# A change to a kernel

A Trainium2 kernel in raw Bass. Each change is traced through the code before it is run; then its result is given, and at the end why.

## The inputs

From the reference program:

~~~python
D_MODEL = 1024
BATCH = 1
SEQ = 256
DEPTH = 1
DEC_BATCH = 8
DEC_SEQ = 8
PAST_LEN = 2048
PAGE_SIZE = 128
D_MIX = D_MODEL
CONV_W = D_MIX // 2
CONV_GROUPS = 8
CONV_K = 3
LRU_W = D_MIX - CONV_W
LRU_HEADS = 8
LRU_HEAD_DIM = LRU_W // LRU_HEADS
LRU_CONV_K = 4
LRU_C = 8.0
N_EXPERTS = 32
TOP_K = 4
D_FF = D_MODEL
SWIGLU_LIMIT = 7.0
SWIGLU_ALPHA = 1.702
MOE_BLOCK = 128
LN_EPS = 1e-5
RMS_EPS = 1e-6
DEEPNORM_ALPHA = (2.0 * DEPTH) ** 0.25
DEEPNORM_BETA = (8.0 * DEPTH) ** -0.25
IN_COLS = 3 * CONV_W + 2 * LRU_W
kernel_name = "hybrid_conv_rglru_moe_decoder_step"
~~~

The reference program's inputs, by name, type and shape:

~~~text
x_prompt: float32 [1, 256, 1024]
x_sample: float32 [8, 8, 1024]
state_conv_a: float32 [1, 8, 2, 512]
state_conv_b: float32 [1, 8, 3, 512]
state_lru_h: float32 [1, 8, 512]
w_in: float32 [1, 1024, 2560]
conv_a_w: float32 [1, 3, 512]
conv_b_w: float32 [1, 4, 512]
conv_b_b: float32 [1, 512]
lru_wa: float32 [1, 8, 64, 64]
lru_ba: float32 [1, 512]
lru_wi: float32 [1, 8, 64, 64]
lru_bi: float32 [1, 512]
lru_lambda: float32 [1, 512]
gn_a: float32 [1, 512]
gn_b: float32 [1, 512]
w_out: float32 [1, 1024, 1024]
ln1_g: float32 [1, 1024]
ln1_b: float32 [1, 1024]
router_w: float32 [1, 1024, 32]
router_b: float32 [1, 32]
exp_w_gate: float32 [1, 32, 1024, 1024]
exp_b_gate: float32 [1, 32, 1024]
exp_w_up: float32 [1, 32, 1024, 1024]
exp_b_up: float32 [1, 32, 1024]
exp_w_down: float32 [1, 32, 1024, 1024]
exp_b_down: float32 [1, 32, 1024]
ln2_g: float32 [1, 1024]
ln2_b: float32 [1, 1024]
~~~

## The kernel

This version passes the check below. Parts that the changes do not touch are left out, as marked.

~~~python
import itertools
import math
from contextlib import ExitStack
import concourse.bass as bass
from concourse import mybir
P = 128
D = 1024
CH = D // P
SEQ = 256
NB, DS = 8, 8
T = SEQ + NB * DS
TILES = [(0, 128), (128, 128), (256, 64)]
CW = 512
CT = CW // P
HIST = 3
SEG = HIST + DS
S0 = HIST + SEQ
FW = S0 + NB * SEG
OW = FW - HIST
NE, TOPK = 32, 4
UT = 64
MAXU = NE + T * TOPK // UT
TABW = MAXU + 2
HALF = D // 2
SLOTW = 4 * D
NSLOT = 6
ALPHA = 2.0 ** 0.25
LIMIT, SWISH = 7.0, 1.702
LN_EPS, RMS_EPS = 1e-5, 1e-6
BELOW, TAKEN = -3e38, 3e38
X1_SHARES = (1, 2, 1)
LRU_C = 8.0
GELU_A, GELU_B = 0.044715, math.sqrt(2.0 / math.pi)
ROW_WA, ROW_WB, ROW_CB, ROW_BA, ROW_BI, ROW_LAM, ROW_GA, ROW_GB = 0, 3, 7, 8, 9, 10, 11, 12
ROW_SA, ROW_SB, ROW_H0, ROW_LG, ROW_LB, ROWS = 13, 29, 53, 61, 63, 65
CHAN = 68
OUT_PA, OUT_PB, OUT_PH, OUT_SA, OUT_SB, OUT_SH, OUTS = 0, 2, 5, 6, 22, 46, 54
IN_GROUPS = [(3, 3), (4, 4), (2, 5), (0, 3), (1, 4)]
LRU_BANKS = [(4, 5), (6, 1), (0, 0)]
CONV_BANKS = [(2, 3), (4, 5), (0, 0)]
LOGIT_BANKS = [1, 4, 3]
CONST_COL = UT
SUM_BANKS = [(5, 6), (7, 4), (2, 2)]
PRIOR = [0, 0, 0, 3, 2, 2]
FIRST_BANKS = (4, 5, 6, 7)
NORM_ORDER = (0, 2, 1)
GI = 4 + 128
BIAS_AFTER = 20
EARLY, LATE, LATER_BY = slice(2, 10), slice(10, 18), 8
LOOP_END = 28
DIRECT = 2
FIRST_PIECES = [(0, 0, 1), (0, 1, 2), (1, 0, 2)]
def hybrid_layer(nc, a):
    fp32, bf16 = mybir.dt.float32, mybir.dt.bfloat16
    i32, u32 = mybir.dt.int32, mybir.dt.uint32
    ALU, ACT, AX = mybir.AluOpType, mybir.ActivationFunctionType, mybir.AxisListType
    with ExitStack() as ctx:
        def sb(name, shape, dt=fp32):
            return ctx.enter_context(nc.sbuf_tensor(name, shape, dt))
        def sem(name):
            return ctx.enter_context(nc.semaphore(name))
# ... lines 62 to 96 left out
        AREA = 4 * SLOTW
        area = sb("area", [P, AREA])
        at = [0]
        def carve(parts, *dims):
            n = math.prod(dims)
            v = area[0:parts, at[0]:at[0] + n]
            at[0] += n
            assert at[0] <= AREA, at[0]
            return v if len(dims) == 1 else v.rearrange("p (a b) -> p a b", b=dims[1])
        xl_pad = carve(P, CT, FW)
        cv_pad = carve(P, CT, FW)
        xc = carve(P, CT, OW)
        decay = carve(P, CT, OW)
        drive = carve(P, CT, OW)
        mult = carve(P, CT, OW)
        gate_c = carve(P, CT, T)
        gl = carve(P, CT, T)
        tmp = carve(P, CT, OW)
        conv_a = mult
        conv_gained = drive
        plain_a = decay
        params = carve(ROWS, CW)
        chan = carve(P, CT, CHAN)
        lam8 = carve(P, 2, CT)
        small = carve(P, 8, CT)
        wa_bd = carve(P, CT, P)
        wi_bd = carve(P, CT, P)
        sq_sum = carve(P, 2, T)
        mixT = sb("mixT", [P, CH, T])
        rms = sb("rms", [P, 6])[:, :]
        states = sb("states", [P, CT, 64])[:, :, :]
        pads = [area[:, i * SLOTW:(i + 1) * SLOTW] for i in range(4)] + [late_pad[:, :]]
        result = area[:, 0:3 * D].rearrange("p (t n) -> p t n", n=D)
        ln2_g, ln2_b = (area[:, SLOTW + i * D:SLOTW + (i + 1) * D] for i in range(2))
        pair_g, pair_b = (area[:, SLOTW + 2 * D + i * HALF:SLOTW + 2 * D + (i + 1) * HALF] for i in range(2))
        unit_area = sb("unit_area", [P, 4 * HALF])
        place = sb("place", [P, 3, NE])[:, :, :]
        gate_of = sb("gate_of", [P, 3, NE])[:, :, :]
        gates_T = ln_b[:, HALF + HALF // 2:HALF + HALF // 2 + P + UT]
        down_bias = ln_b[:, 0:HALF]
        y_least = ln_b[:, HALF:HALF + HALF // 2].bitcast(bf16)
        area, AREA = unit_area, 4 * HALF
        at[0] = 0
# ... lines 140 to 165 left out
        rests = [unit_area[:, 0:D], unit_area[:, D:2 * D]]
        xT_flat = xT[:, :, :].rearrange("p c t -> p (c t)")
        mixT_flat = mixT[:, :, :].rearrange("p c t -> p (c t)")
        x_parts = [xT_flat[:, k * HALF:(k + 1) * HALF].bitcast(bf16) for k in range(5)] + \
            [mixT_flat[:, k * HALF:(k + 1) * HALF].bitcast(bf16) for k in range(3)]
        x_rows = mixT_flat[:, 3 * HALF:4 * HALF]
        xTu = mixT_flat[:, 4 * HALF:5 * HALF]
        states_out = mixT_flat[0:OUTS, 0:CW]
        bias_raw = mixT_flat[0:3 * NE, 0:2 * D].rearrange("p (m n) -> p m n", m=2)
        chosen = sb("chosen", [P, 3, NE], bf16)
        expert_at = sb("expert_at", [1, NE], i32)
        gate_part = sb("gate_part", [P, 3])
        bank = [ctx.enter_context(nc.psum_tensor(f"bank{i}", [P, 512], fp32)) for i in range(8)]
        S = {n: sem(n) for n in (
            "params_in gatew_in router_in ln1_in ln2_in "
            "ident_ok four_ok consts_ok pads_ok bd_zero hist_ok "
            "xt_psum xt_dve xt_act chan_psum chan_ok lam_dve lam_act lam_ok "
            "proj_done xl_ok gl_ok c_ok bank_dve plain_ok xc_ok gates_psum sig_ok gelu_in gelu_t ath_ok one_m mult_ok "
            "x_scaled h_ok sqb_ok rmsb_psum rmsb_in rmsb_ok yb_ok conv_ok gained_ok squared sqa_ok rmsa_psum rmsa_in rmsa_ok "
            "cv_ok states_ok states_psum states_sb states_dma "
            "lru_psum lru_left out_psum resid_ok chunks_used var_ok rstd_ok shift_ok norm_ok "
            "x1t_psum x1t_act part_psum part_ok logit_psum top_ok exp_ok chosen_ok rank_psum "
            "expert_col_ok expert_psum tab_ok bias_in bias_split gu_bias_used down_bias_in gates_T_psum gates_T_ok "
            "hi_ok rest_ok mid_ok low_zero parts_ok "
            "sel_ok "
            "gate_done gate_free up_done up_free sig_done glu_ok hid_ok banks_open "
            "member_ok gathered rows_ok xu_psum xu_ok hu_psum hu_ok y_done y_ok "
            "gate_slot_ok y_hi_ok y_rest_ok y_mid_ok gate_ident_ok gated_ok spread_psum spread_ok seeded combined "
            "ln2_centred ln2_var ln2_rstd ln2_scaled out_dma dve_step act_step pool_step sp_step").split()}
        slot_loaded = [sem(f"slot_loaded{i}") for i in range(NSLOT)]
        pad_loaded = [sem(f"pad_loaded{i}") for i in range(NSLOT)]
# ... lines 197 to 207 left out
        def slot_src(s, e):
            m = experts[s // 2]
            rows = m[e, (s % 2) * HALF:(s % 2 + 1) * HALF, :] if isinstance(e, int) else \
                m[bass.ds(e, 1), (s % 2) * HALF:(s % 2 + 1) * HALF, :].rearrange("o k n -> (o k) n")
            return rows.rearrange("(p c) n -> p (c n)", p=P)
        def pad_of(e, s):
            return pads[(NSLOT * (e - 1) + s - DIRECT) % len(pads)]
        def slot(s):
            return ring[:, s, :].rearrange("p (c n) -> p c n", n=D)
        def logits(t):
            return bank[LOGIT_BANKS[t]][:, 0:NE + 8 - TOPK]
        def sum_bank(t, h_):
            b = bank[SUM_BANKS[t][h_]]
            return b[:, :] if t < 2 else b[UT * h_:UT * h_ + UT, :]
        def sample_cols(v_, j):
            w_ = v_[:, j, S0:OW]
            return bass.AP(tensor=w_.tensor, offset=w_.offset, ap=[w_.ap[0], (SEG, NB), (1, DS)])
        @block.sync
        def _(sp):
            for t, (t0, n) in enumerate(TILES):
                src = a["x_prompt"][0, t0:t0 + n, :] if t < 2 else a["x_sample"].rearrange("b s d -> (b s) d")
                sp.dma_start(x[0:n, t, :], src).then_inc(x_in[t], 16)
            for i, (g, s) in enumerate(IN_GROUPS[:3]):
                group = ring[:, s, :].rearrange("p (c n) -> p c n", n=CW)
                if i == 0:
                    for c in range(CH):
                        sp.dma_start(group[:, c, :], w_in_v[:, c, g * CW:(g + 1) * CW])\
                            .then_inc(arrived[c] if c < CH - 1 else slot_loaded[s], 16)
                    continue
                if i == 1:
                    sp.wait_ge(S["params_in"], 16 * 13)
                sp.dma_start(group, w_in_v[:, :, g * CW:(g + 1) * CW]).then_inc(slot_loaded[s], 16)
            sp.wait_ge(S["bd_zero"], 1)
            for dst, name in ((wa_bd, "lru_wa"), (wi_bd, "lru_wi")):
                for odd in range(2):
                    sp.dma_start(dst[64 * odd:64 * odd + 64, :, 64 * odd:64 * odd + 64],
                                 a[name][0].rearrange("(j two) i o -> two i j o", two=2)[odd])\
                        .then_inc(S["gatew_in"], 16)
            for i in range(3):
                for m in range(2):
                    sp.dma_start(bias_raw[i * NE:(i + 1) * NE, m, :], biases[m]).then_inc(S["bias_in"], 16)
            for s in range(3):
                sp.dma_start(ring[:, s, :], slot_src(s, 0)).then_inc(slot_loaded[s], 16)
            sp.dma_start(router_w[:, :, :], a["router_w"][0].rearrange("(c p) e -> p c e", p=P))\
                .then_inc(S["router_in"], 16)
            sp.dma_start(router_b[:, :], a["router_b"].partition_broadcast(P).rearrange("p o n -> p (o n)"))\
                .then_inc(S["router_in"], 16)
            for v, name in ((ln_g, "ln1_g"), (ln_b, "ln1_b")):
                sp.dma_start(v[:, :], a[name].partition_broadcast(P).rearrange("p o n -> p (o n)"))\
                    .then_inc(S["ln1_in"], 16)
            for i, (g, s) in enumerate(IN_GROUPS[3:]):
# ... lines 259 to 277 left out
            for name, col, n in (("prompt_conv_a", OUT_PA, 2), ("prompt_conv_b", OUT_PB, 3),
# ... lines 279 to 282 left out
                if "conv" in name:
                    dst = dst.rearrange("b k c -> (b k) c")
                sp.dma_start(dst, states_out[col:col + n, :]).then_inc(S["states_dma"], 16)
            for t in range(3):
                sp.wait_ge(x1_ok[t], X1_SHARES[t])
            for g in range(4):
                h_ = g % 2
                sp.dma_start(down_bias[g * NE:(g + 1) * NE, :], a["exp_b_down"][0][:, h_ * HALF:(h_ + 1) * HALF])\
                    .then_inc(S["down_bias_in"], 16)
            def pad_load(s, e, dst, expert):
                if s < NSLOT - 1:
                    sp.wait_ge(slot_loaded[s + 1], e * 16 + 16 * PRIOR[s + 1])
                else:
                    sp.wait_ge(slot_loaded[0], e * 16 + 16)
                sp.sem_inc(S["sp_step"], 1)
                sp.dma_start(dst, slot_src(s, expert)).then_inc(pad_loaded[s], 16)
            sp.wait_ge(S["tab_ok"], 1)
            used = sp.value_load(units_through[0:1, 0:1], min_val=1, max_val=MAXU)
# ... lines 301 to 354 left out
            for t, (t0, n) in enumerate(TILES):
                for h_ in range(2):
# ... lines 357 to 360 left out
                    src = result[:, t, cols] if t < 2 else result[UT * h_:UT * h_ + UT, 2, 0:HALF]
                    sp.dma_start(dst, src).then_inc(S["out_dma"], 16)
            sp.wait_ge(S["out_dma"], 96)
            sp.wait_ge(S["states_dma"], 96)
        @block.gpsimd
        def _(pool):
            g = nc.gpsimd
            step = [0]
            def settle(ins):
                step[0] += 1
                ins.then_inc(S["pool_step"], 1)
                pool.wait_ge(S["pool_step"], step[0])
            settle(g.memset(ident[:, :], 0.0))
            g.affine_select(out=ident[:, :], in_=ident[:, :], compare_op=ALU.not_equal, fill=1.0, base=0,
                            pattern=[[-1, P]], channel_multiplier=1).then_inc(S["ident_ok"], 1)
            pool.wait_ge(S["ident_ok"], 1)
            settle(g.memset(gate_and_ident[:, :, :], 0.0))
            g.tensor_copy(gate_and_ident[:, :, 4:], ident[:, :].unsqueeze(1).to_broadcast([P, 3, P]))\
                .then_inc(S["gate_ident_ok"], 1)
            g.memset(gate_parts[:, :, :, :], 0.0).then_inc(S["gate_ident_ok"], 1)
            g.memset(ones[:, :], 1.0).then_inc(S["consts_ok"], 1)
            settle(g.memset(ones_bf[:, :], 1.0))
            g.affine_select(out=earlier_bf[:, :], in_=ones_bf[:, :], compare_op=ALU.is_gt, fill=0.0, base=0,
                            pattern=[[1, P]], channel_multiplier=-1).then_inc(S["consts_ok"], 1)
            pool.wait_ge(S["consts_ok"], 2)
            g.tensor_copy(earlier_twice[:, :, :], earlier_bf[0:UT, 0:UT].unsqueeze(1).to_broadcast([UT, 2, UT]))
            settle(g.iota(iota_i[:, :], pattern=[[1, P]], base=0, channel_multiplier=0))
            g.tensor_copy(iota_e[:, :], iota_i[:, 0:NE]).then_inc(S["consts_ok"], 1)
            g.tensor_copy(iota_s[:, :], iota_i[:, 0:UT]).then_inc(S["consts_ok"], 1)
            g.tensor_scalar(unit_steps[:, :], iota_i[:, 1:T // UT], UT, None, ALU.mult).then_inc(S["consts_ok"], 1)
            pool.wait_ge(S["consts_ok"], 5)
            settle(g.iota(iota_i[:, 0:TABW], pattern=[[UT, TABW]], base=1, channel_multiplier=0))
            settle(g.tensor_copy(unit_base[:, :], iota_i[:, 0:TABW]))
            settle(g.iota(iota_i[:, 0:1], pattern=[[1, 1]], base=1, channel_multiplier=1))
            g.tensor_copy(part_1[:, :], iota_i[:, 0:1]).then_inc(S["consts_ok"], 1)
            pool.wait_ge(S["chan_ok"], 1)
            samples = slice(S0, FW)
            for j in range(CT):
                last = g.tensor_copy(
                    xl_pad[:, j, samples].rearrange("p (b s) -> p b s", s=SEG)[:, :, 0:3],
                    chan[:, j, ROW_SB:ROW_SB + 3 * NB].rearrange("p (b k) -> p b k", k=3))
                last = g.tensor_copy(
                    cv_pad[:, j, samples].rearrange("p (b s) -> p b s", s=SEG)[:, :, 1:3],
                    chan[:, j, ROW_SA:ROW_SA + 2 * NB].rearrange("p (b k) -> p b k", k=2))
                last.then_inc(S["hist_ok"], 1)
            def put(col, n, src):
                return g.tensor_copy(states[:, :, col:col + n], src)
            def put_samples(j, col, n, src, first_col):
                return g.tensor_copy(
                    states[:, j, col:col + n * NB].rearrange("p (b k) -> p b k", k=n),
                    src.rearrange("p (b s) -> p b s", s=SEG)[:, :, first_col:first_col + n])
            pool.wait_ge(S["xl_ok"], CT)
            put(OUT_PB, 3, xl_pad[:, :, S0 - 3:S0])
            for j in range(CT):
                put_samples(j, OUT_SB, 3, xl_pad[:, j, samples], SEG - 3)
            pool.wait_ge(S["h_ok"], 1)
            put(OUT_PH, 1, xc[:, :, SEQ - 1:SEQ])
            for j in range(CT):
                g.tensor_copy(states[:, j, OUT_SH:OUT_SH + NB], xc[:, j, S0 + DS - 1:OW:SEG])
            pool.wait_ge(S["cv_ok"], 4 * 2)
            put(OUT_PA, 2, cv_pad[:, :, S0 - 2:S0])
            for j in range(CT):
                last = put_samples(j, OUT_SA, 2, cv_pad[:, j, samples], SEG - 2)
            last.then_inc(S["states_ok"], 1)
            pool.wait_ge(S["ln1_in"], 32)
            pool.wait_ge(S["norm_ok"], 1)
            pool.wait_ge(x1_ok[0], 1)
            settle(g.tensor_tensor(x[0:UT, 2, :], x[0:UT, 2, :], ln_g[0:UT, :], ALU.mult))
            g.tensor_tensor(x[0:UT, 2, :], x[0:UT, 2, :], ln_b[0:UT, :], ALU.add).then_inc(x1_ok[2], 1)
            pool.wait_ge(x1_ok[2], 1)
            pool.wait_ge(S["norm_ok"], 2)
            settle(g.tensor_tensor(x[:, 1, 0:HALF], x[:, 1, 0:HALF], ln_g[:, 0:HALF], ALU.mult))
            g.tensor_tensor(x[:, 1, 0:HALF], x[:, 1, 0:HALF], ln_b[:, 0:HALF], ALU.add).then_inc(x1_ok[1], 1)
            pool.wait_ge(x1_ok[1], 2)
            pool.wait_ge(S["out_psum"], 4)
            g.memset(x_parts[7][UT:P, :], 0.0).then_inc(S["low_zero"], 1)
            pool.wait_ge(S["tab_ok"], 1)
            pool.wait_ge(S["parts_ok"], 3)
            pool.wait_ge(S["low_zero"], 1)
            def move_pads(e, before, src, slots=range(NSLOT)):
                used = pool.value_load(units_through[0:1, before], min_val=1, max_val=MAXU)
                freed = (half_used[0], S["gate_done"], half_used[1], S["up_done"], half_used[2], S["y_done"])
                for s in slots:
                    pool.wait_ge(pad_loaded[s], (e - (s < DIRECT)) * 16)
                    pool.wait_ge(freed[s], used)
                    pool.sem_inc(S["pool_step"], 1)
                    if s > slots[0] or s == 0:
                        before_it = (s - 1) % NSLOT
                        pool.wait_ge(slot_loaded[before_it], (e - (s == 0)) * 16 + 16 * (PRIOR[before_it] + 1))
                        pool.sem_inc(S["pool_step"], 1)
                    for c in range(3):
                        g.tensor_copy(ring[:, s, c * D:(c + 1) * D], src(s)[:, c * D:(c + 1) * D])
                    g.tensor_copy(ring[:, s, 3 * D:], src(s)[:, 3 * D:]).then_inc(slot_loaded[s], 16)
            move_pads(1, slice(0, 1), lambda s: pad_of(1, s), range(DIRECT, NSLOT))
            move_pads(2, slice(1, 2), lambda s: pad_of(2, s))
# ... lines 456 to 458 left out
            for last in range(LOOP_END, NE - 2):
                move_pads(last, slice(last - 1, last), lambda s, last=last: pad_of(last, s))
            pool.wait_ge(S["ln2_in"], 96)
            for t in range(2):
                for h_ in range(2):
                    cols = slice(h_ * HALF, (h_ + 1) * HALF)
                    pool.wait_ge(S["ln2_scaled"], 2 * t + h_ + 1)
                    g.tensor_tensor(result[:, t, cols], result[:, t, cols], ln2_b[:, cols], ALU.add)\
                        .then_inc(ln2_ok[t], 1)
        @block.scalar
        def _(act):
            s_ = nc.scalar
            step = [0]
            def settle(ins):
                step[0] += 1
                ins.then_inc(S["act_step"], 1)
                act.wait_ge(S["act_step"], step[0])
            for row, name, n in ((ROW_WA, "conv_a_w", 3), (ROW_WB, "conv_b_w", 4)):
                act.dma_start(params[row:row + n, :], a[name][0]).then_inc(S["params_in"], 16)
            for row, name in ((ROW_CB, "conv_b_b"), (ROW_BA, "lru_ba"), (ROW_BI, "lru_bi"), (ROW_LAM, "lru_lambda"),
                              (ROW_GA, "gn_a"), (ROW_GB, "gn_b")):
                act.dma_start(params[row:row + 1, :], a[name]).then_inc(S["params_in"], 16)
# ... lines 481 to 496 left out
            act.wait_ge(S["lam_dve"], 1)
            s_.activation(small[:, 1, :], small[:, 0, :], ACT.Exp, scale=-1.0).then_inc(S["lam_act"], 1)
            act.wait_ge(S["lam_dve"], 2)
            s_.activation(small[:, 3, :], small[:, 2, :], ACT.Ln).then_inc(S["lam_act"], 1)
            for j in range(CT):
                act.wait_ge(S["proj_done"], j + 1)
                s_.copy(xl_pad[:, j, HIST:S0], bank[FIRST_BANKS[j]][:, 0:SEQ])
                s_.copy(xl_pad[:, j, S0:FW].rearrange("p (b s) -> p b s", s=SEG)[:, :, HIST:SEG],
                        bank[FIRST_BANKS[j]][:, SEQ:T].rearrange("p (b s) -> p b s", s=DS)).then_inc(S["xl_ok"], 1)
            for j in range(CT):
                act.wait_ge(S["proj_done"], CT + j + 1)
                s_.copy(gl[:, j, :], bank[j][:, 0:T]).then_inc(S["gl_ok"], 1)
            def gate_sigmoids(j):
                act.wait_ge(S["gates_psum"], j + 1)
                s_.activation(decay[:, j, :], bank[4][:, 0:OW], ACT.Sigmoid, bias=chan[:, j, ROW_BA:ROW_BA + 1])
                s_.activation(drive[:, j, :], bank[5][:, 0:OW], ACT.Sigmoid, bias=chan[:, j, ROW_BI:ROW_BI + 1])\
                    .then_inc(S["sig_ok"], 1)
            for j in range(CT):
                act.wait_ge(S["proj_done"], 2 * CT + j + 1)
                s_.copy(gate_c[:, j, :], bank[j][:, 0:T]).then_inc(S["c_ok"], 1)
                gate_sigmoids(j)
            act.wait_ge(S["gelu_in"], 1)
            s_.activation(tmp[:, :, 0:T], tmp[:, :, 0:T], ACT.Tanh, scale=GELU_B).then_inc(S["gelu_t"], 1)
            act.wait_ge(S["lam_ok"], 1)
            act.wait_ge(S["sig_ok"], CT)
            for j in range(CT):
                settle(s_.activation(mult[:, j, :], decay[:, j, :], ACT.Tanh, scale=lam8[:, 1, j:j + 1]))
                s_.activation(decay[:, j, :], decay[:, j, :], ACT.Exp, scale=lam8[:, 0, j:j + 1])\
                    .then_inc(S["ath_ok"], 1)
            act.wait_ge(S["one_m"], 1)
            s_.activation(mult, mult, ACT.Sqrt).then_inc(S["mult_ok"], 1)
            act.wait_ge(S["xt_psum"], 3)
# ... lines 529 to 532 left out
            for j in range(CT):
                last = s_.mul(mixT[:, CT + j, :], mixT[:, CT + j, :], chan[:, j, ROW_GB:ROW_GB + 1])
            last.then_inc(S["yb_ok"], 1)
            for j in range(CT):
                act.wait_ge(S["conv_ok"], j + 1)
                s_.mul(conv_gained[:, j, :], conv_a[:, j, :], chan[:, j, ROW_GA:ROW_GA + 1])\
                    .then_inc(S["gained_ok"], 1)
            act.wait_ge(S["rmsb_in"], 1)
# ... lines 541 to 547 left out
            def states_copied():
                act.wait_ge(S["states_psum"], 1)
                s_.copy(states_out, bank[2][0:OUTS, :]).then_inc(S["states_sb"], 1)
            def x1t(t, h_, count):
                act.wait_ge(S["x1t_psum"], count)
                s_.copy(xT[:, 4 * h_:4 * h_ + 4, t * P:(t + 1) * P],
                        bank[((2, 3), (4, 5))[t][h_]][:, :].rearrange("p (c n) -> p c n", c=4))\
                    .then_inc(S["x1t_act"], 1)
            def logit_parts(t):
                n = TILES[t][1]
                act.wait_ge(S["part_psum"], NORM_ORDER.index(t) + 1)
                s_.copy(logit_part[:, t, 0:n], bank[LOGIT_BANKS[t]][:, 0:n]).then_inc(S["part_ok"], 1)
            def root(t):
                n = TILES[t][1]
                act.wait_ge(S["var_ok"], NORM_ORDER.index(t) + 1)
                s_.activation(rstd[0:n, t:t + 1], rstd[0:n, t:t + 1], ACT.Sqrt).then_inc(S["rstd_ok"], 1)
            def normed(t, cols):
                n = TILES[t][1]
                act.wait_ge(S["shift_ok"], NORM_ORDER.index(t) + 1)
                s_.activation(x[0:n, t, cols], x[0:n, t, cols], ACT.Identity, bias=shift[0:n, t:t + 1],
                              scale=rstd[0:n, t:t + 1]).then_inc(S["norm_ok"], 1)
# ... lines 569 to 588 left out
            def high_part(t):
                n = TILES[t][1]
                act.wait_ge(x1_ok[t], X1_SHARES[t])
                s_.copy(x_parts[3 * t][0:n, :], x[0:n, t, :]).then_inc(S["hi_ok"], 1)
# ... lines 593 to 620 left out
            def unit(u, more_to_come):
                act.wait_ge(S["gate_free"], u + 1)
                s_.activation(sig, bank[0][:, :], ACT.Sigmoid, scale=SWISH).then_inc(S["sig_done"], 1)
                if more_to_come:
                    act.wait_ge(S["gathered"], u + 2)
# ... lines 626 to 642 left out
            with act.Fori(0, n_last) as u:
                unit(u, True)
            unit(n_last, False)
            for t in range(2):
# ... lines 647 to 649 left out
                for h_ in range(2):
                    cols = slice(h_ * HALF, (h_ + 1) * HALF)
                    act.wait_ge(S["ln2_centred"], 2 * t + h_ + 1)
                    s_.mul(result[:, t, cols], result[:, t, cols], rstd[:, t:t + 1]).then_inc(S["ln2_scaled"], 1)
            act.wait_ge(S["ln2_var"], 3)
            for rows in (slice(UT, P), slice(0, UT)):
                s_.activation(rstd[rows, 2:3], rstd[0:UT, 2:3], ACT.Sqrt).then_inc(S["ln2_rstd"], 1)
        @block.vector
        def _(dve):
            v = nc.vector
            step = [0]
            def settle(ins):
                step[0] += 1
                ins.then_inc(S["dve_step"], 1)
                dve.wait_ge(S["dve_step"], step[0])
            v.memset(wa_bd, 0.0)
            v.memset(wi_bd, 0.0).then_inc(S["bd_zero"], 1)
            v.memset(xl_pad[:, :, 0:HIST], 0.0)
            v.memset(cv_pad[:, :, 0:HIST], 0.0)
            v.memset(cv_pad[:, :, S0:FW].rearrange("p c (b s) -> p c b s", s=SEG)[:, :, :, 0], 0.0)\
                .then_inc(S["pads_ok"], 1)
            dve.wait_ge(S["ident_ok"], 1)
            v.reduce_sum(four_ident[:, :], ident[:, :].rearrange("p (j e) -> p e j", e=NE), AX.X)\
                .then_inc(S["four_ok"], 1)
            for t in range(3):
                dve.wait_ge(S["xt_psum"], t + 1)
                if t < 2:
                    v.tensor_copy(xT[:, 0:4, t * P:(t + 1) * P], bank[2 * t][:, :].rearrange("p (c n) -> p c n", c=4))\
                        .then_inc(S["xt_dve"], 1)
                else:
                    v.tensor_copy(xT[:, 0:4, 2 * P:T], bank[4][:, 0:256].rearrange("p (c n) -> p c n", c=4))\
                        .then_inc(S["xt_dve"], 1)
            dve.wait_ge(S["chan_psum"], 1)
            v.tensor_copy(chan[:, :, 0:ROWS], bank[3][:, 0:CT * CHAN].rearrange("p (c n) -> p c n", c=CT)[:, :, 0:ROWS])\
                .then_inc(S["chan_ok"], 1)
            dve.wait_ge(S["chan_ok"], 1)
            lam = chan[:, :, ROW_LAM]
            ab, q, w, lnw, d, rec, res, extra = (small[:, i, :] for i in range(8))
            v.scalar_tensor_tensor(ab, lam, -1.0, lam, ALU.mult, ALU.max).then_inc(S["lam_dve"], 1)
# ... lines 689 to 703 left out
            v.tensor_scalar(lam8[:, 1, :], res, LRU_C, None, ALU.mult).then_inc(S["lam_ok"], 1)
            dve.wait_ge(S["hist_ok"], CT)
            dve.wait_ge(S["pads_ok"], 1)
            for j in range(CT):
                dve.wait_ge(S["xl_ok"], j + 1)
# ... lines 709 to 740 left out
            def masked_v(j):
                dve.wait_ge(S["proj_done"], 3 * CT + j + 1)
                v.tensor_tensor(cv_pad[:, j, HIST:S0], bank[j][:, 0:SEQ], gate_c[:, j, 0:SEQ], ALU.mult)\
                    .then_inc(S["cv_ok"], 1)
                v.tensor_tensor(cv_pad[:, j, S0:FW].rearrange("p (b s) -> p b s", s=SEG)[:, :, HIST:SEG],
                                bank[j][:, SEQ:T].rearrange("p (b s) -> p b s", s=DS),
                                gate_c[:, j, SEQ:T].rearrange("p (b s) -> p b s", s=DS), ALU.mult)\
                    .then_inc(S["cv_ok"], 1)
# ... lines 749 to 777 left out
            def conv_a_tile(j):
                dve.wait_ge(S["cv_ok"], 2 * (j + 1))
                settle(v.tensor_scalar(conv_a[:, j, :], cv_pad[:, j, 1:1 + OW], chan[:, j, ROW_WA:ROW_WA + 1],
                                       None, ALU.mult))
                for k in range(1, 3):
                    last = v.scalar_tensor_tensor(conv_a[:, j, :], cv_pad[:, j, 1 + k:1 + k + OW],
                                                  chan[:, j, ROW_WA + k:ROW_WA + k + 1], conv_a[:, j, :],
                                                  ALU.mult, ALU.add)
                    if k == 1:
                        settle(last)
                last.then_inc(S["conv_ok"], 1)
            def gated_a(j):
                dve.wait_ge(S["proj_done"], 4 * CT + j + 1)
                dve.wait_ge(S["gained_ok"], j + 1)
                for dst, conv, s in ((mixT[:, j, :], conv_gained, "bank_dve"),
                                     (plain_a[:, j, 0:T], conv_a, "plain_ok")):
                    v.tensor_tensor(dst[:, 0:SEQ], bank[j][:, 0:SEQ], conv[:, j, 0:SEQ], ALU.mult)
                    v.tensor_tensor(dst[:, SEQ:T].rearrange("p (b s) -> p b s", s=DS),
                                    bank[j][:, SEQ:T].rearrange("p (b s) -> p b s", s=DS), sample_cols(conv, j),
                                    ALU.mult).then_inc(S[s], 1)
# ... lines 798 to 801 left out
            def inv_rms_in(col, s):
                for n, c0, c1 in ((P, col, col + 2), (UT, col + 2, col + 3)):
                    last = v.tensor_scalar(rms[0:n, c0:c1], bank[7][0:n, c0:c1], 1.0 / CW, RMS_EPS, ALU.mult, ALU.add)
                settle(last)
                v.reciprocal(rms[:, col:col + 2], rms[:, col:col + 2])
                v.reciprocal(rms[0:UT, col + 2:col + 3], rms[0:UT, col + 2:col + 3]).then_inc(S[s], 1)
# ... lines 808 to 816 left out
            def add_product(t, banks, col, s):
                n = TILES[t][1]
                for h_ in range(2):
                    src = banks[h_][0:n, :] if t < 2 else banks[h_][UT * h_:UT * h_ + UT, :]
                    last = v.scalar_tensor_tensor(x[0:n, t, h_ * 512:(h_ + 1) * 512], src,
                                                  rms[0:n, col + t:col + t + 1],
                                                  x[0:n, t, h_ * 512:(h_ + 1) * 512], ALU.mult, ALU.add)
                last.then_inc(S[s], 1)
# ... lines 825 to 833 left out
            def moments(halves, t, n, s):
                v.bn_stats(stats[0:n, t, 0:6], halves[0])
                settle(v.bn_stats(stats[0:n, t, 6:12], halves[1]))
                inverse_variance(t, n, s)
            def inverse_variance(t, n, s):
                settle(v.bn_aggr(mean_var[0:n, t, :], stats[0:n, t, :].rearrange("p (a b) -> p a b", b=6)))
                settle(v.tensor_scalar(rstd[0:n, t:t + 1], mean_var[0:n, t, 1:2], LN_EPS, None, ALU.add))
                v.reciprocal(rstd[0:n, t:t + 1], rstd[0:n, t:t + 1]).then_inc(S[s], 1)
            def base_logits(t):
                n, i = TILES[t][1], NORM_ORDER.index(t)
                dve.wait_ge(S["rstd_ok"], i + 1)
                v.tensor_scalar(shift[0:n, t:t + 1], mean_var[0:n, t, 0:1], rstd[0:n, t:t + 1], -1.0,
                                ALU.mult, ALU.mult).then_inc(S["shift_ok"], 1)
                dve.wait_ge(S["shift_ok"], i + 1)
                settle(v.scalar_tensor_tensor(logit_base[0:n, t, :], bank[7][0:n, CONST_COL:CONST_COL + NE],
                                              shift[0:n, t:t + 1], logit_offset[0:n], ALU.mult, ALU.add))
            def affine(t, cols):
                settle(v.scalar_tensor_tensor(x[:, t, cols], x[:, t, cols], mean_var[:, t, 0:1], ln_g[:, cols],
                                              ALU.subtract, ALU.mult))
                v.scalar_tensor_tensor(x[:, t, cols], x[:, t, cols], rstd[:, t:t + 1], ln_b[:, cols],
                                       ALU.mult, ALU.add).then_inc(x1_ok[t], 1)
            dve.wait_ge(S["ln1_in"], 32)
            def residual(t):
                n, i = TILES[t][1], NORM_ORDER.index(t)
                dve.wait_ge(S["out_psum"], i + 1)
                dve.wait_ge(S["lru_left"], 3)
                add_product(t, [bank[i] for i in CONV_BANKS[t]], 3, "resid_ok")
                dve.wait_ge(S["resid_ok"], i + 1)
                moments([x[0:n, t, h_ * HALF:(h_ + 1) * HALF] for h_ in range(2)], t, n, "var_ok")
            def half_residual(t, h_, done):
                cols = slice(h_ * HALF, (h_ + 1) * HALF)
                dve.wait_ge(S["out_psum"], done)
                v.scalar_tensor_tensor(x[:, t, cols], bank[CONV_BANKS[t][h_]][:, :], rms[:, 3 + t:4 + t], x[:, t, cols],
                                       ALU.mult, ALU.add).then_inc(S["resid_ok"], 1)
                dve.wait_ge(S["resid_ok"], done)
                settle(v.bn_stats(stats[:, t, 6 * h_:6 * h_ + 6], x[:, t, cols]))
# ... lines 870 to 896 left out
            def first_members(t, rank_at):
                settle(v.scalar_tensor_tensor(first_place[:, t:t + 1], rank_at, 1.0, chosen[:, t, 0:1], ALU.add, ALU.mult))
                v.tensor_scalar(first_member[:, t, :], place_of_row, first_place[:, t:t + 1], None,
                                ALU.is_equal).then_inc(S["member_ok"], 1)
# ... lines 901 to 912 left out
            def members(where, u):
                for t in range(3):
                    last = v.tensor_scalar(member[:, t, :], iota_s[:, :], unit_base[:, u], where(t),
                                           ALU.add, ALU.is_equal)
                last.then_inc(S["member_ok"], 1)
# ... lines 918 to 943 left out
            settle(v.scalar_tensor_tensor(place, pos, 1.0, chosen[:, :, :], ALU.add, ALU.mult))
            def gated_members(src, e):
                v.tensor_copy(scatter[:, :, :].rearrange("p t (h s) -> p t h s", h=2),
                              src[:, :, :].unsqueeze(2).to_broadcast([P, 3, 2, UT]))
                v.tensor_copy(gate_and_ident[:, :, 0:4].unsqueeze(2), gate_parts[:, :, e, :])\
                    .then_inc(S["gated_ok"], 1)
# ... lines 950 to 1051 left out
        def _(pe):
            mm = nc.tensor.matmul
            def early_warm(n):
                for _ in range(n):
                    mm(bank[6][:, 0:P], ident[:, :], ident[:, :], start=True, stop=True)
            pe.wait_ge(S["ident_ok"], 1)
            early_warm(5)
            for t, (t0, n) in enumerate(TILES):
# ... lines 1060 to 1063 left out
                                               ident[0:n, 0:n])
                last.then_inc(S["xt_psum"], 1)
            early_warm(1)
            pe.wait_ge(S["xt_dve"], 3)
            pe.wait_ge(S["xt_act"], 3)
            def by_channel():
                pe.wait_ge(S["params_in"], 16 * 13)
                for j in range(CT):
                    last = nc.tensor.transpose(bank[3][:, j * CHAN:j * CHAN + ROWS], params[:, j * P:(j + 1) * P],
                                               ident[0:ROWS, 0:ROWS])
                last.then_inc(S["chan_psum"], 1)
            def gate_products(j):
                pe.wait_ge(S["xc_ok"], j + 1)
                if j:
                    pe.wait_ge(S["sig_ok"], j)
                mm(bank[4][:, 0:OW], wa_bd[:, j, :], xc[:, j, :], start=True, stop=True)
                mm(bank[5][:, 0:OW], wi_bd[:, j, :], xc[:, j, :], start=True, stop=True)\
                    .then_inc(S["gates_psum"], 1)
            def sum_squares(col, ok, s):
                pe.wait_ge(S[ok], 1)
                for t, (t0, n) in enumerate(TILES):
                    last = mm(bank[7][0:n, col + t:col + t + 1], sq_sum[:, col // 3, t0:t0 + n], ones[:, 0:1],
                              start=True, stop=True)
                last.then_inc(S[s], 1)
            seen = [0] * NSLOT
            first_slot = IN_GROUPS[0][1]
            seen[first_slot] = 1
            w = ring[:, first_slot, :].rearrange("p (c n) -> p c n", n=CW)
            for c in range(CH):
                pe.wait_ge(arrived[c] if c < CH - 1 else slot_loaded[first_slot], 16)
                for j in range(CT):
                    last = mm(bank[FIRST_BANKS[j]][:, 0:T], w[:, c, j * P:(j + 1) * P], xT[:, c, :],
                              start=c == 0, stop=c == CH - 1)
                    if c == CH - 1:
# ... lines 1098 to 1101 left out
            for gi, (g, s) in enumerate(IN_GROUPS):
# ... lines 1103 to 1106 left out
                for j in range(CT):
# ... lines 1108 to 1122 left out
                    if gi == 4 and j == 1:
                        pe.wait_ge(S["consts_ok"], 6)
                        pe.wait_ge(S["sqb_ok"], 1)
                        mm(bank[7][:, UT:UT + 2 * NE], ones[:, :], const_part, start=True, stop=True)
                        sum_squares(0, "sqb_ok", "rmsb_psum")
            def out_product(t, banks, grp, s):
                t0, n = TILES[t]
                sides = [(h_, c) for h_ in range(2) for c in range(CT)] if t < 2 else \
                    [(h_, c) for c in range(CT) for h_ in range(2)]
                for h_, c in sides:
                    out = bank[banks[h_]][0:n, :] if t < 2 else bank[banks[h_]][UT * h_:UT * h_ + UT, :]
                    last = mm(out, mixT[:, grp * CT + c, t0:t0 + n], slot(s)[:, c, h_ * 512:(h_ + 1) * 512],
                              start=c == 0, stop=c == CT - 1, skip_group_check=t == 2)
                return last
            pe.wait_ge(S["yb_ok"], 1)
            pe.wait_ge(slot_loaded[5], 32)
            pe.wait_ge(S["sig_ok"], CT)
            for t in range(3):
                if t:
# ... lines 1142 to 1150 left out
            def half_product(t, h_):
                t0, n = TILES[t]
                for c in range(CT):
                    last = mm(bank[CONV_BANKS[t][h_]][:, :], mixT[:, c, t0:t0 + n],
                              slot(3)[:, c, h_ * 512:(h_ + 1) * 512], start=c == 0, stop=c == CT - 1)
                last.then_inc(S["out_psum"], 1)
            def states_rows():
                pe.wait_ge(S["states_ok"], 1)
                for j in range(CT):
                    last = nc.tensor.transpose(bank[2][0:OUTS, j * P:(j + 1) * P], states[:, j, 0:OUTS],
                                               ident[:, :])
                last.then_inc(S["states_psum"], 1)
            def x1t(t, chunks, done):
                n = TILES[t][1]
                pe.wait_ge(S["resid_ok"], done)
                for c in chunks:
                    b, col = ((2, 4)[t] + c // 4, (c % 4) * P) if t < 2 else (0, c * n)
                    last = nc.tensor.transpose(bank[b][:, col:col + n], x[0:n, t, c * P:(c + 1) * P],
                                               ident[0:n, 0:n])
                last.then_inc(S["x1t_psum"], 1)
            def router(t, chunks, copied):
                t0, n = TILES[t]
                pe.wait_ge(S["x1t_act"], copied)
                for c in chunks:
                    j = c % 4
                    last = mm(bank[LOGIT_BANKS[t]][j * NE:(j + 1) * NE, 0:n], gained_w[:, c, :], xT[:, c, t0:t0 + n],
                              start=c < 4, stop=c >= 4, tile_position=(0, j * NE), skip_group_check=True)
                return last
            def logit_sum(t):
                n = TILES[t][1]
                pe.wait_ge(S["part_ok"], NORM_ORDER.index(t) + 1)
                mm(bank[LOGIT_BANKS[t]][0:n, 0:NE], logit_part[:, t, 0:n], four_ident[:, :], start=True, stop=True)\
                    .then_inc(S["logit_psum"], 1)
            def stay_warm(n, b=6):
                for _ in range(n):
                    mm(bank[b][:, 0:CH * NE], ident[:, :], router_w[:, :, :].rearrange("p c e -> p (c e)"),
                       start=True, stop=True)
# ... lines 1188 to 1191 left out
            half_product(1, 1)
            pe.wait_ge(S["four_ok"], 1)
            x1t(1, lower, 3)
            router(0, whole, 2).then_inc(S["part_psum"], 1)
# ... lines 1196 to 1203 left out
            def rank_in_tile(out, t, experts, alone):
                n = TILES[t][1]
                before_it = earlier_bf[:, :] if t < 2 else earlier_twice[:, :, :].rearrange("p a n -> p (a n)")
                return mm(out, before_it, chosen[0:n, t, experts], start=alone, stop=True)
            def members_of(out, t, experts, first):
                n = TILES[t][1]
                return mm(out, ones_bf[0:n, :], chosen[0:n, t, experts], start=first, stop=False)
            def first_gather(t):
                n = TILES[t][1]
                pe.wait_ge(x1_ok[t], X1_SHARES[t])
                for side in range(2):
                    last = mm(bank[7][side * UT:(side + 1) * UT, :], first_member[0:n, t, :],
                              x[0:n, t, side * HALF:(side + 1) * HALF], start=t == 0, stop=t == 1,
                              skip_group_check=True)
                return last
# ... lines 1219 to 1221 left out
            pe.wait_ge(S["chosen_ok"], 1)
            rank_in_tile(bank[5][:, 0:1], 0, one, True).then_inc(S["rank_psum"], 1)
            pe.wait_ge(S["chosen_ok"], 2)
            members_of(bank[6][:, 0:1], 0, one, True)
# ... lines 1226 to 1246 left out
            def gather():
                for k in range(8):
                    for side in range(2):
                        last = mm(bank[3][side * UT:(side + 1) * UT, :], member[:, k // 3, :],
                                  x_parts[k][:, side * HALF:(side + 1) * HALF], start=k == 0, stop=k == 7,
                                  skip_group_check=True)
                last.then_inc(S["gathered"], 1)
            def transposed(b, src, s):
                for c in range(4):
                    last = nc.tensor.transpose(bank[b][:, c * P:(c + 1) * P],
                                               src.rearrange("p (k c) -> p c k", c=4)[:, c, :], ident[:, :])
                last.then_inc(S[s], 1)
            def open_bank(b):
                return mm(bank[b][:, :], ones_bf[0:3 * NE, :], bias_parts[:, 0, 0:HALF], start=True, stop=True)
# ... lines 1261 to 1272 left out
            def gates_transposed():
                pe.wait_ge(S["tab_ok"], 1)
                open_bank(7)
                open_bank(6).then_inc(S["banks_open"], 1)
                pe.wait_ge(S["gated_ok"], 1)
                for t, (t0, n) in enumerate(TILES):
                    last = nc.tensor.transpose(bank[3][0:NE, t0:t0 + n], gate_of[0:n, t, :], ident[0:n, 0:n])
                last.then_inc(S["gates_T_psum"], 1)
# ... lines 1281 to 1302 left out
            def biased(b, m):
                for side in range(2):
                    last = mm(bank[b][side * UT:(side + 1) * UT, :], bias_sel[:, :],
                              bias_parts[:, m, side * HALF:(side + 1) * HALF], start=True, stop=False, skip_group_check=True)
                return last
            def gated_biases():
                pe.wait_ge(S["down_bias_in"], 64)
                for g, t, h_ in ((0, 0, 0), (1, 0, 1), (2, 1, 0), (3, 1, 1), (0, 2, 0), (1, 2, 1)):
                    rows = slice(g * NE, (g + 1) * NE)
                    cols = slice(0, P) if t < 2 else slice(P, P + UT)
                    mm(sum_bank(t, h_), gates_T[rows, cols], down_bias[rows, :],
                       start=False, stop=False, skip_group_check=True)
            def combine(u):
                pe.wait_ge(S["spread_ok"], u + 1)
                pe.wait_ge(S["y_ok"], u + 1)
                for t, (t0, n) in enumerate(TILES):
                    for k in range(3):
                        for h_ in range(2):
                            rows = slice(UT * h_, UT * h_ + UT)
                            mm(sum_bank(t, h_), spread[rows, t, 4:4 + n], y_parts[k][rows, :],
                               start=False, stop=False, skip_group_check=True)
            def last_combine():
                pe.wait_ge(S["spread_ok"], n_last + 1)
                pe.wait_ge(S["y_ok"], n_last + 1)
                for t, (t0, n) in enumerate(TILES):
                    for h_ in range(2):
                        rows = slice(UT * h_, UT * h_ + UT)
                        last = mm(sum_bank(t, h_), spread_last[rows, t * GI + 4:t * GI + 4 + n], y_last[rows, :],
                                  start=False, stop=True, skip_group_check=True)
                    last.then_inc(S["combined"], 1)
            def unit(u, e, results=None, more_to_come=True):
                pe.wait_ge(S["sel_ok"], u + 1)
                biased(0, 0)
# ... lines 1336 to 1358 left out
            def later_units(first, end):
                with pe.Fori(first, end) as before:
                    e = pe.value_load(unit_expert[0:1, bass.ds(before + 1, 1)], min_val=0, max_val=NE - 1)
                    pe.wait_ge(S["spread_ok"], before + 1)
                    unit(before + 1, e, lambda: combine(before))
# ... lines 1364 to 1373 left out
_INS = ["x_prompt", "x_sample", "state_conv_a", "state_conv_b", "state_lru_h", "w_in", "conv_a_w", "conv_b_w",
# ... lines 1375 to 1377 left out
_OUTS = [("y_prompt", (1, SEQ, D)), ("y_sample", (NB, DS, D)), ("prompt_conv_a", (1, 1, 2, CW)),
         ("prompt_conv_b", (1, 1, 3, CW)), ("prompt_lru_h", (1, 1, CW)), ("sample_conv_a", (1, NB, 2, CW)),
         ("sample_conv_b", (1, NB, 3, CW)), ("sample_lru_h", (1, NB, CW))]
def kernel(**inputs):
# ... lines 1382 to 1386 left out
    for name in _INS:
        v = np.ascontiguousarray(inputs[name])
        arrays[f"in_{name}"] = v
        args[name] = nc.dram_tensor(f"in_{name}", v.shape, mybir.dt.from_np(v.dtype), kind="ExternalInput").ap()
    for name, shape in _OUTS:
        args[name] = nc.dram_tensor(f"out_{name}", shape, mybir.dt.float32, kind="ExternalOutput").ap()
# ... lines 1393 to 1396 left out
~~~

## The check

Each version is built for the chip and then run in the instruction-level simulator with its race detector on. The run must end, and the outputs must be finite and agree with the reference within bounds. A version can fail by a data race, a semaphore race, a deadlock, NaN or inf, wrong values, a read of memory that it has not written, or a refusal by the build. The simulator fills memory that was never written with NaN and refuses most reads of bytes that still belong to an earlier tile.

## Change 1, to the kernel above

~~~diff
--- before.py
+++ after.py
@@ -119,8 +119,8 @@
         chan = carve(P, CT, CHAN)
         lam8 = carve(P, 2, CT)
         small = carve(P, 8, CT)
-        wa_bd = carve(P, CT, P)
-        wi_bd = carve(P, CT, P)
+        gate_w = carve(P, CT, P)
+        input_bias = carve(P, CT, 2)
         sq_sum = carve(P, 2, T)
         mixT = sb("mixT", [P, CH, T])
         rms = sb("rms", [P, 6])[:, :]
@@ -178,7 +178,7 @@
         bank = [ctx.enter_context(nc.psum_tensor(f"bank{i}", [P, 512], fp32)) for i in range(8)]
         S = {n: sem(n) for n in (
             "params_in gatew_in router_in ln1_in ln2_in "
-            "ident_ok four_ok consts_ok pads_ok bd_zero hist_ok "
+            "ident_ok four_ok consts_ok pads_ok input_bias_ok hist_ok "
             "xt_psum xt_dve xt_act chan_psum chan_ok lam_dve lam_act lam_ok "
             "proj_done xl_ok gl_ok c_ok bank_dve plain_ok xc_ok gates_psum sig_ok gelu_in gelu_t ath_ok one_m mult_ok "
             "x_scaled h_ok sqb_ok rmsb_psum rmsb_in rmsb_ok yb_ok conv_ok gained_ok squared sqa_ok rmsa_psum rmsa_in rmsa_ok "
@@ -237,10 +237,10 @@
                 if i == 1:
                     sp.wait_ge(S["params_in"], 16 * 13)
                 sp.dma_start(group, w_in_v[:, :, g * CW:(g + 1) * CW]).then_inc(slot_loaded[s], 16)
-            sp.wait_ge(S["bd_zero"], 1)
-            for dst, name in ((wa_bd, "lru_wa"), (wi_bd, "lru_wi")):
+            for name, other in (("lru_wa", 0), ("lru_wi", 1)):
                 for odd in range(2):
-                    sp.dma_start(dst[64 * odd:64 * odd + 64, :, 64 * odd:64 * odd + 64],
+                    out = 64 * (odd ^ other)
+                    sp.dma_start(gate_w[64 * odd:64 * odd + 64, :, out:out + 64],
                                  a[name][0].rearrange("(j two) i o -> two i j o", two=2)[odd])\
                         .then_inc(S["gatew_in"], 16)
             for i in range(3):
@@ -403,6 +403,12 @@
                     cv_pad[:, j, samples].rearrange("p (b s) -> p b s", s=SEG)[:, :, 1:3],
                     chan[:, j, ROW_SA:ROW_SA + 2 * NB].rearrange("p (b k) -> p b k", k=2))
                 last.then_inc(S["hist_ok"], 1)
+            pool.wait_ge(S["hist_ok"], CT)
+            for odd in range(2):
+                for rows in (slice(0, 64), slice(64, P)):
+                    settle(g.tensor_copy(input_bias[rows, :, odd:odd + 1],
+                                         chan[64 * odd:64 * odd + 64, :, ROW_BI:ROW_BI + 1]))
+            pool.sem_inc(S["input_bias_ok"], 1)
             def put(col, n, src):
                 return g.tensor_copy(states[:, :, col:col + n], src)
             def put_samples(j, col, n, src, first_col):
@@ -509,8 +515,12 @@
             def gate_sigmoids(j):
                 act.wait_ge(S["gates_psum"], j + 1)
                 s_.activation(decay[:, j, :], bank[4][:, 0:OW], ACT.Sigmoid, bias=chan[:, j, ROW_BA:ROW_BA + 1])
-                s_.activation(drive[:, j, :], bank[5][:, 0:OW], ACT.Sigmoid, bias=chan[:, j, ROW_BI:ROW_BI + 1])\
-                    .then_inc(S["sig_ok"], 1)
+                act.wait_ge(S["input_bias_ok"], 1)
+                for odd in range(2):
+                    src = slice(64 * (1 - odd), 64 * (1 - odd) + 64)
+                    last = s_.activation(drive[64 * odd:64 * odd + 64, j, :], bank[5][src, 0:OW], ACT.Sigmoid,
+                                         bias=input_bias[src, j, odd:odd + 1])
+                last.then_inc(S["sig_ok"], 1)
             for j in range(CT):
                 act.wait_ge(S["proj_done"], 2 * CT + j + 1)
                 s_.copy(gate_c[:, j, :], bank[j][:, 0:T]).then_inc(S["c_ok"], 1)
@@ -662,8 +672,6 @@
                 step[0] += 1
                 ins.then_inc(S["dve_step"], 1)
                 dve.wait_ge(S["dve_step"], step[0])
-            v.memset(wa_bd, 0.0)
-            v.memset(wi_bd, 0.0).then_inc(S["bd_zero"], 1)
             v.memset(xl_pad[:, :, 0:HIST], 0.0)
             v.memset(cv_pad[:, :, 0:HIST], 0.0)
             v.memset(cv_pad[:, :, S0:FW].rearrange("p c (b s) -> p c b s", s=SEG)[:, :, :, 0], 0.0)\
@@ -1076,9 +1084,13 @@
                 pe.wait_ge(S["xc_ok"], j + 1)
                 if j:
                     pe.wait_ge(S["sig_ok"], j)
-                mm(bank[4][:, 0:OW], wa_bd[:, j, :], xc[:, j, :], start=True, stop=True)
-                mm(bank[5][:, 0:OW], wi_bd[:, j, :], xc[:, j, :], start=True, stop=True)\
-                    .then_inc(S["gates_psum"], 1)
+                for b, other in ((4, 0), (5, 1)):
+                    for odd in range(2):
+                        heads = slice(64 * odd, 64 * odd + 64)
+                        out = slice(64 * (odd ^ other), 64 * (odd ^ other) + 64)
+                        last = mm(bank[b][out, 0:OW], gate_w[heads, j, out], xc[heads, j, :], start=True, stop=True,
+                                  skip_group_check=True)
+                last.then_inc(S["gates_psum"], 1)
             def sum_squares(col, ok, s):
                 pe.wait_ge(S[ok], 1)
                 for t, (t0, n) in enumerate(TILES):
~~~

### Trace

1. Hunks in order.
- Carve: `wa_bd`, `wi_bd` (512 fp32 each) become `gate_w` (512) and `input_bias` (8); `sq_sum` moves down.
- Semaphores: `bd_zero` goes, `input_bias_ok` arrives.
- Sync: the `bd_zero` wait goes; four DMAs fill blocks of `gate_w`.
- Pool: a wait on `hist_ok`, four copies from `chan` into `input_bias`, one `sem_inc`.
- Scalar: the input-gate sigmoid splits into two 64-partition halves that swap halves of bank 5.
- Vector: two memsets go.
- Tensor: two 128x128 products become four 64x64 products into banks 4 and 5.

2. Layout. Offsets in fp32 elements: `FW` = 259 + 88 = 347 and `OW` = 344, so `small` ends at 13040. `gate_w` takes 13040 to 13552, `input_bias` to 13560, `sq_sum` to 14200 (formerly 14704). The limit is 16384. Does `sq_sum` now alias a different pad? Pad 3 covers 12288 to 16384, and both old and new positions lie wholly inside it. `result` ends at 3072 and the ln2 rows end at 8192. So the same overlay holds, and the new buffers die at the sigmoids. No new overlap.

3. Is `gate_w` fully written without its memset? `out = 64 * (odd ^ other)`. For `lru_wa`: odd 0 gives rows 0-63, cols 0-63; odd 1 gives rows 64-127, cols 64-127. For `lru_wi`: odd 0 gives rows 0-63, cols 64-127; odd 1 gives rows 64-127, cols 0-63. Four disjoint quarters over all 4 j: every byte is covered. Destination shape 64x4x64 equals source `i j o`. Nothing else writes the region earlier, so the lost `bd_zero` wait guarded only the lost memsets. The count on `gatew_in` stays 4 x 16 = 64. The tensor engine's wait on it is in left-out lines, which the diff leaves alone.

4. Products, j = 0. Bank 4: odd 0 uses rows 0-63, output 0-63; odd 1 uses rows 64-127, output 64-127, the `lru_wa` blocks. Bank 5: odd 0 reads `gate_w[0:64, j, 64:128]`, the even `lru_wi` head, into partitions 64-127; odd 1 reads `gate_w[64:128, j, 0:64]` into partitions 0-63. Both operands of each product start on the same partition, K = 64, M = 64, N = 344, one bank. Every start is 0 or 64, so array positions (0,0), (64,64), (0,64), (64,0) are legal.

5. Do two row tiles collide in one bank? The two products into bank 4 come from row tiles 0 and 64 and may overlap in time. The Trainium skill's PSUM page quotes a vendor warning that different row tiles may not access one bank together, but its measured errors are for one bank and one 32-partition quadrant, with different quadrants clean for pairs of two different engines. Here the outputs occupy quadrants 0-1 and 2-3, disjoint, in bank 5 likewise. The passing `combine` has this exact shape for t = 2: `spread[rows...]` at row 64*h_ into `sum_bank(2, h_)`, bank 2, partitions 64*h_. Some doubt remains from the vendor sentence; the quadrant distinction answers it.

6. Accumulation: each product has `start=True, stop=True`. On that PSUM page the clear covers the bank in the written quadrants only, so neither half clears the other's, and nothing accumulates anyway.

7. Does one increment cover four products? `last.then_inc(S["gates_psum"], 1)` sits on (5, odd 1). The Trainium skill's tensor engine page says matmuls complete in program order even when packed, so a single increment on the last is sound. `gates_psum` still climbs 1 per j, and `gate_sigmoids(j)` waits j+1.

8. Bank reuse: for j = 1, the tensor engine waits `sig_ok` >= 1, carried by the odd = 1 half. The decay sigmoid and odd = 0 half precede it in ScalarE's strict FIFO, the PSUM page's description. After j = 3, `sig_ok` = 4, matching `pe.wait_ge(S["sig_ok"], CT)` and the scalar's own wait. The increment count per j is still one.

9. Scalar operands. odd 0: `src` = 64-127, output `drive[0:64]`, bias `input_bias[64:128, j, 0:1]`. odd 1: `src` = 0-63, output `drive[64:128]`, bias `input_bias[0:64, j, 1:2]`. Input and bias share partitions; the output moves by 64. Is that move accepted? The tail activation writes `rstd[slice(UT, P), 2:3]` from `rstd[0:UT, 2:3]`, so ScalarE already moves a half. Values: drive 0-63 gets the even head, which step 4 put in 64-127. Correct.

10. Bias. Column `odd` receives `chan[64*odd:64*odd+64, :, ROW_BI]` in both halves. Scalar reads column 0 at rows 64-127, holding the even half's biases, and column 1 at rows 0-63, holding the odd half's. Both match step 9. Shapes are 64x4x1 on each side, and both operands are SBUF.

11. Is Pool allowed to copy from partitions 0-63 to 64-127? The GPSIMD page says ordinary work stays with each core's 16 partitions; it states no rule against an output start different from the input's. This is the least supported operand. The start partitions are multiples of 32, and no printed line refuses it. The core-crossing hazard named there concerns a preceding Pool write; `chan` is written by VectorE and covered by `pool.wait_ge(S["chan_ok"], 1)`.

12. Pool ordering. `hist_ok` reaches 4 by Pool's own four increments, so that wait ends. Each copy goes through `settle`, which raises `pool_step` and waits for it; later settles use the same Python counter. The bare `sem_inc`s on `pool_step` come in `move_pads`, after the last printed settle. `pool.sem_inc(S["input_bias_ok"], 1)` is a sequencer instruction, which the PSUM page warns is no completion signal by itself; here all four copies have been waited for first. It has a single increment and waits at 1.

13. Cycle? Scalar waits on Pool; Pool up to that point waits only on its own steps and `chan_ok` from VectorE, itself behind the transposes and parameter DMAs, none of which need `gate_sigmoids`. No cycle.

14. Removed names: printed lines outside the hunks use no `wa_bd`, `wi_bd` or `bd_zero`. The vector engine's next memsets of the pads depended on neither.

15. Weighing: storage, counts, values and orders all close. The riskiest access is the pair of row tiles in one bank, closed by `out` selecting disjoint quadrants; second is Pool's half-moving copy. A pass is forecast, with the residual risk in those two operand rules.

Verdict before the run: it passes the check (chance of passing: 87 in 100).

### Result

The version passed the check. It also gave the right result on a Trainium2 chip.

## Why change 1 passed

A near version failed with a data race:

~~~text
RaceCondition: Serialization hazard (Pool instruction with Q7 core 4 writing SBUF partitions 64-79 then Pool instruction with Q7 core 0 writing SBUF partitions 64-79): the earlier instruction is Pool instruction #30 and engine Pool is only synchronized with Pool instructions through #21 when the current instruction issues; two Q7 cores both reading, or both writing, the same 16 SBUF partitions at the same time can corrupt data and hang the Pool engine (seen on trn2 hardware). Make the Pool engine wait for the earlier instruction's completion before it issues the current one.
Earlier instruction:
[cut]
~~~

From that version to this one:

~~~diff
--- before.py
+++ after.py
@@ -404,9 +404,10 @@
                     chan[:, j, ROW_SA:ROW_SA + 2 * NB].rearrange("p (b k) -> p b k", k=2))
                 last.then_inc(S["hist_ok"], 1)
+            pool.wait_ge(S["hist_ok"], CT)
             for odd in range(2):
                 for rows in (slice(0, 64), slice(64, P)):
-                    last = g.tensor_copy(input_bias[rows, :, odd:odd + 1],
-                                         chan[64 * odd:64 * odd + 64, :, ROW_BI:ROW_BI + 1])
-            last.then_inc(S["input_bias_ok"], 1)
+                    settle(g.tensor_copy(input_bias[rows, :, odd:odd + 1],
+                                         chan[64 * odd:64 * odd + 64, :, ROW_BI:ROW_BI + 1]))
+            pool.sem_inc(S["input_bias_ok"], 1)
             def put(col, n, src):
                 return g.tensor_copy(states[:, :, col:col + n], src)
~~~

The riskiest place is the Pool copies into `input_bias`. The rule, as the message shows it, counts Q7 cores from an operand's start partition. A copy to `input_bias[64:128]` therefore has core 0 writing partitions 64-79, where a full 128-partition copy has core 4.

The copies just before are full ones: the history copies write `xl_pad` and `cv_pad` and read `chan` from partition 0. The near version issued the `input_bias` copies straight after them. Its message shows core 4 then core 0 writing 64-79, with Pool synchronized only through #21 while #30 was outstanding. The earlier party is likely a history copy, since its operand spans more than 64 partitions; the message does not name it.

`pool.wait_ge(S["hist_ok"], CT)` closes this: four increments, one per j, each on that j's second copy. Each core takes Pool instructions in order, as the GPSIMD page describes, so the first copies are covered too. `settle` guards the other side: the fourth copy reads `chan[64:128]` with cores 0-3 and must finish before full-width `put` copies follow. It also makes the bare `sem_inc` of `input_bias_ok` follow completed copies. Which of the two changes alone would suffice is not run.

The trace in hindsight. The forecast was right, but the decisive Pool hazard was not seen: step 12 cited the guarding lines only for wait termination and completion. Step 11 is too narrow in "The core-crossing hazard named there concerns a preceding Pool write; `chan` is written by VectorE": that is the page's hazard, but the preceding history copies are Pool instructions, and the message's hazard covers two cores both writing or both reading the same 16 partitions, so `chan` reads count as well. Step 2 is false in "the ln2 rows end at 8192": `pair_b` ends at 4096 + 2048 + 1024 = 7168; the conclusion stands. The right result on a chip settles, for this run, the half-moving Pool copy of step 11 and the row-tile pair of step 5. Step 3 left the tensor engine's `gatew_in` wait to left-out lines.

To carry over. When a GpSimd copy starts at a different partition from the Pool instructions around it, work out which Q7 core touches each 16 partitions for reads and writes, and find a completed wait on both sides.
